# A change to a kernel

A Trainium2 kernel in Tile. Each change is traced through the code before it is run; then its result is given, and at the end why.

## The inputs

From the reference program:

~~~python
D_MODEL = 1024
BATCH = 1
SEQ = 256
DEPTH = 1
M_HEADS = 4
M_HEAD_DIM = 128
M_WIDTH = M_HEADS * M_HEAD_DIM
M_CONV = 4
M_CHUNK = 64
A_HEADS = 8
A_HEAD_DIM = 64
A_WIDTH = A_HEADS * A_HEAD_DIM
MOBA_BLOCK = 256
MOBA_TOPK = 3
Q_BLOCK = 64
ROPE_THETA = 10000.0
D_FF = ((8 * D_MODEL + 3 * 256 - 1) // (3 * 256)) * 256
N_MOD = 6
IN_SPLITS = (M_WIDTH, M_WIDTH, M_WIDTH, M_WIDTH, M_HEADS, M_HEADS, A_WIDTH, A_WIDTH, A_WIDTH, D_MODEL, D_MODEL)
D_IN = 4 * M_WIDTH + 2 * M_HEADS + 3 * A_WIDTH + 2 * D_MODEL
F_GATE_OFFSET = 4 * M_WIDTH + M_HEADS
RMS_EPS = 1e-6
POOL_WINDOWS = (2, 4, 8, 16)
N_POOL_GROUPS = len(POOL_WINDOWS)
POOL_GROUP_DIM = D_MODEL // 8
POOL_WIDTH = N_POOL_GROUPS * POOL_GROUP_DIM
SSD_WIDTH = D_MODEL
SSD_HEAD_DIM = 64
SSD_HEADS = SSD_WIDTH // SSD_HEAD_DIM
SSD_GROUPS = 2
HEADS_PER_GROUP = SSD_HEADS // SSD_GROUPS
SSD_STATE = 128
SSD_CONV = 4
SSD_CHUNK = 128
CONV_DIM = SSD_WIDTH + 2 * SSD_GROUPS * SSD_STATE
PEER_HEADS = 8
D_KEY = 256
def setup_inputs(seed=0):
    out = dict(first_inputs(seed))
    for name, value in second_inputs(seed + 1).items():
        if name != "x":
            out[name + "_2"] = value
    return out
def setup_inputs(seed=0):
    import zlib
    import numpy as np
    out = dict(_drawn_inputs(seed))
    spreads = {}
    factors = {'ada_b': 2.704,
     'norm1_g': 8.0,
     'norm2_g': 7.099,
     'conv_b': 64.0,
     'm_norm_g': 8.0,
     'norm_mix_2': 6.003,
     'norm_ffn_2': 22.064,
     'pool_b_2': 8.0,
     'pool_scale_2': 3.61,
     'conv_b_2': 21.836,
     'd_skip_2': 200.0,
     'ssd_norm_2': 36.118,
     'norm_final_2': 25.711}
    for name, (base, spread) in spreads.items():
        noise = np.random.default_rng([zlib.crc32(name.encode()), seed]).standard_normal(out[name].shape)
        drawn = base * np.exp(spread * noise) if base else spread * noise
        out[name] = jnp.asarray(drawn.astype(out[name].dtype))
    for name, factor in factors.items():
        out[name] = (out[name] * factor).astype(out[name].dtype)
    return out
~~~

## The kernel

This version passes the check below. Parts that the changes do not touch are left out, as marked.

~~~python
from contextlib import ExitStack
import numpy as np
import concourse.bass as bass
import concourse.tile as tile
from concourse import mybir
from concourse._compat import with_exitstack
F32 = mybir.dt.float32
F32R = mybir.dt.float32r
BF = mybir.dt.bfloat16
F16 = mybir.dt.float16
I32 = mybir.dt.int32
U32 = mybir.dt.uint32
AF = mybir.ActivationFunctionType
OP = mybir.AluOpType
AX = mybir.AxisListType
P = 128
T = 256
TE = T + 2
D = 1024
KD = 8
NF = 22
BIG = 1.0e30
TWO_PI = 6.283185307179586
MAGIC = 12582912.0
PI_F = 3.1415925
GSC = 32768.0
PRM = [
    ("ab1", 48), ("ab2", 48), ("n1", 8), ("n2", 8), ("nf", 8), ("nmix", 8), ("nffn", 8), ("nfin", 8),
    ("ssdn", 8), ("bmq", 4), ("bmk", 4), ("bmo", 4), ("baq", 4), ("bak", 4), ("bga", 8), ("bgb", 8),
    ("cw1", 32), ("cb1", 8), ("mng", 4), ("cw2", 48), ("cb2", 12), ("poolb", 4), ("pools", 4), ("dsk", 8),
    ("bif", 1), ("dtb", 1), ("alog", 1),
]
PO = {}
# ... lines 34 to 37 left out
NPRM = _o
CST = [("ident", 128), ("iota", 128), ("invf", 1), ("half_pi", 1)]
CS1 = [("mA", 256), ("tri", 128), ("selr", 512), ("sel4", 512), ("selt", 128), ("rotT", 128)]
CS3 = [("mB", 128), ("invc", 64)]
CO = {}
NCST = []
for _t, _l in enumerate((CST, CS1, CS3)):
    _o = 0
    for _n, _w in _l:
        CO[_n] = (_t, _o, _w)
        _o += _w
    NCST.append(_o)
MIX = [0, 1, 2, 3, 4, 5, 6, 8, 9, 10, 11, 7]
WO2 = [(a, f) for f in MIX for a in range(3)] + [(a, f) for a in range(3, 8) for f in MIX]
@with_exitstack
def two_block_kernel(ctx, tc, I, out, dbg=None):
    nc = tc.nc
    V, S, G, PE = nc.vector, nc.scalar, nc.gpsimd, nc.tensor
    const = ctx.enter_context(tc.tile_pool(name="const", bufs=1))
    ppool = ctx.enter_context(tc.tile_pool(name="pp", bufs=3, space=bass.MemoryType.PSUM))
    spool = ctx.enter_context(tc.tile_pool(name="sp", bufs=5, space=bass.MemoryType.PSUM))
    rawp = ctx.enter_context(tc.tile_pool(name="raw", bufs=4))
    hip = ctx.enter_context(tc.tile_pool(name="hi", bufs=3))
    lop = ctx.enter_context(tc.tile_pool(name="lo", bufs=3))
    hpool = ctx.enter_context(tc.tile_pool(name="hp", bufs=1))
    front = ctx.enter_context(ExitStack())
    smallp = front.enter_context(tc.tile_pool(name="small", bufs=2))
    adap = front.enter_context(tc.tile_pool(name="ada", bufs=2))
    ring = [0]
    def rawt():
        ring[0] += 1
        if ring[0] % 3 == 0 and "back" not in cur:
            return adap.tile([P, 1024], F32, name="ada")
        return rawp.tile([P, 1024], F32, name="raw")
    cur = {}
    tab = {"pre": None, "ops": []}
    def after(ins, prev):
        tc.add_manual_dep(ins.ins, prev.ins.name, mybir.DependencyInfo(
            mybir.DependencyClass.NoSync, mybir.DependencyReason.DATA), reason="issue order")
    def table(name):
        p = S.preload_act_table_set(name)
        for o in tab["ops"] or [tab["pre"]]:
            if o is not None:
                after(p, o)
        tab["pre"], tab["ops"] = p, []
    def lnexp():
        table("natural_log_exp_and_others")
    def silu_set():
        table("silu_and_others")
    def act(*a, **k):
        i = S.activation(*a, **k)
        after(i, tab["pre"])
        tab["ops"].append(i)
        return i
    def pp():
        return ppool.tile([P, 512], F32, name="pp")
    def sp():
        return spool.tile([P, 512], F32, name="sp")
    prm = const.tile([P, NPRM], F32, name="prm")
    cst = [const.tile([P, NCST[0]], F32, name="cst"), None, None]
    xT = const.tile([P, KD, T], F32, name="xT")
    hH = hpool.tile([P, KD, TE], F32R, name="hH")
    hL = hpool.tile([P, KD, TE], F32R, name="hL")
    cur["crow1"] = crow = smallp.tile([P, D], F32, name="crow", bufs=1)
    mod = const.tile([P, 96], F32, name="mod")
    gs = const.tile([P, 4, KD], F32, name="gs")
    ones = const.tile([P, P], F32, name="ones")
    def dma(dst, src):
        tc.keep_in_program_order(nc.sync.dma_start(dst, src))
    p1 = ExitStack()
    q1 = p1.enter_context(tc.tile_pool(name="q1", bufs=1))
    smo = q1.tile([P, 4, T], F32, name="smo")
    vm = q1.tile([P, 2, 512], F32, name="vm")
# ... lines 111 to 115 left out
    eps = const.tile([P, 1], F32, name="eps")
    V.memset(eps, 1e-6)
    eps2 = const.tile([P, 1], F32, name="eps2")
    V.memset(eps2, 1e-12)
    def pc(n, i=0, w=1):
        o, _ = PO[n]
        return prm[:, o + i:o + i + w]
    def cs_(n):
        t, o, w = CO[n]
        return cst[t][:, o:o + w]
# ... lines 126 to 128 left out
    def ada_list(w, ms, kind="g"):
        return [(kind[(i * KD + k) % len(kind)], I["ada%d" % w][m, k], (w, m, k)) for i, m in enumerate(ms) for k in range(KD)]
    def w_items(name, n, mix=(), lo=0, at=None):
        at = at or {}
        for j, a in enumerate(mix):
            at.setdefault(lo + (j * (n - lo)) // len(mix), []).append(a)
        for i in range(n):
            items.append(("w", I[name][i], None))
            items.extend(at.get(i, []))
    late = []
    def front_ada(k):
        if k < KD:
            items.append(("d", I["ada1"][1, k], (1, 1, k)))
            items.append(("d", I["ada1"][0, k], (1, 0, k)))
    for k in range(KD):
        front_ada(k)
        items.append(("w", I["wst"][k], None))
        items.append(("w", I["wst"][8 + k], None))
    items.append(("c", None, None))
    attn = ada_list(1, [2, 3, 4], "d")
    w_items("win", 28, attn[:22], 11)
    w_items("pmo", 8, attn[22:])
    w_items("wout", 8)
    ffn = ada_list(1, [5], "d") + [("c", None, None)] + ada_list(2, [0, 1, 2, 3, 4], "d")
    w_items("wgu", 44, ffn[3:30], 12, {6: ffn[:1], 8: ffn[1:2], 10: ffn[2:3]})
    w_items("wdn", 22, ffn[30:])
    w_items("win2", 24)
    w_items("wout2", 12)
    w_items("wq", 16)
    w_items("edn", 128)
    w_items("eup", 128, [("c", None, None)] + ada_list(2, [5], "d"), 68)
    LA = 2 if 1 else 3
    st = {"pos": 0, "prep": 0}
    held = {}
    def prep(pos):
# ... lines 164 to 167 left out
        while st["prep"] < min(upto, len(items)):
# ... lines 169 to 172 left out
            elif kind == "w":
                raw = rawt()
                dma(raw, ap)
                hi = hip.tile([P, 1024], F32R, name="hi")
                lo = lop.tile([P, 1024], F32R, name="lo")
                cur["hi"] = S.activation(hi, raw, AF.Copy)
                cur["n"] = cur.get("n", 0) + 1
                if cur.get("gp") and cur["n"] % cur["gp"] == 0:
                    G.tensor_tensor(lo, raw, hi.bitcast(F32), OP.subtract)
                else:
                    cur["lo"] = V.tensor_tensor(lo, raw, hi.bitcast(F32), OP.subtract)
                    if cur["n"] < 3:
                        paced(cur["lo"], "mt0")
                held[i] = (hi, lo)
            else:
                raw = rawt()
# ... lines 189 to 191 left out
    def do_ada(kind, raw, info):
# ... lines 193 to 198 left out
        def rest():
            if kind == "g":
                S.activation(raw, raw, AF.Copy, accum_out=mod[:, o:o + 1])
            if k == KD - 1 and (w, m) not in ((1, 0), (1, 1)):
                V.tensor_tensor(mod[:, o - 7:o + 1], mod[:, o - 7:o + 1], pc("ab%d" % w, m * 8, 8), OP.add)
        if kind == "d" or (w, m) == (1, 0):
            flush()
            rest()
        else:
            pending.append(rest)
    pending = []
    def flush():
        while pending:
            pending.pop(0)()
    def ada_run():
        while st["pos"] < len(items) and items[st["pos"]][0] != "w":
            i = st["pos"]
            prep(i)
            flush()
            if items[i][0] != "c":
                do_ada(items[i][0], held.pop(i), items[i][2])
            st["pos"] += 1
    def nxt():
        flush()
        ada_run()
        i = st["pos"]
        prep(i)
        st["pos"] += 1
        return held.pop(i)
    def mcol(w, m, k):
        o = (w - 1) * 48 + m * 8 + k
        return mod[:, o:o + 1]
    def mm3(ps, lh, ll, rh, rl, start, stop):
        m = PE.matmul(ps, lh, rh, start=start, stop=False)
        PE.matmul(ps, lh, rl, start=False, stop=False)
        PE.matmul(ps, ll, rh, start=False, stop=stop)
        return m
    cur["h"] = (hH, hL, T)
    def proj(ps):
        hi, lo = nxt()
        mH, mL, n = cur["h"]
        for k in range(KD):
            b = slice(k * P, (k + 1) * P)
            m = mm3(ps[:, :n], hi[:, b], lo[:, b], mH[:, k, :n], mL[:, k, :n], k == 0, k == KD - 1)
            if k == 0 and lag["wait"]:
                lag["wait"] -= 1
                if lag["wait"] == 0:
                    after(m, lag["mm"])
    lag = {"wait": 0}
    gens = []
    def paced(ins, to="lo"):
        after(ins, cur[to])
        return ins
    def tick():
        if gens:
            try:
                next(gens[0])
            except StopIteration:
                gens.pop(0)
    def drain_gens():
        while gens:
            tick()
    def rstd_of(ps, n, name, bias=None, pool=None):
        pool = pool or smallp
        l = pool.tile([P, T], F32, name="lnt", bufs=1)
        act(l, ps, AF.Ln, bias=eps if bias is None else bias, scale=1.0 / n)
        r = pool.tile([P, T], F32, name=name, bufs=1)
        act(r, l, AF.Exp, scale=-0.5)
        cur["lnt"] = l
        return r
    def sumsq_mm(ps, sq, k, n):
        PE.matmul(ps, ones, sq, start=(k == 0), stop=(k == n - 1))
    def square(src, scale=None):
        sq = smallp.tile([P, T], F32, name="sq", bufs=3)
        if scale is None:
            S.activation(sq, src, AF.Square)
        else:
            S.activation(sq, src, AF.Square, scale=scale)
        return sq
    def make_gs(i, w, msc, gname):
        V.scalar_tensor_tensor(gs[:, i], mod[:, (w - 1) * 48 + msc * 8:][:, :8], 1.0, pc(gname, 0, 8), OP.add, OP.mult)
    def mod_tile(dH, dL, rstd, i, w, msh, k, pool=None, dve=False):
        t = (pool or smallp).tile([P, T], F32, name="mt", bufs=3)
        g, b = gs[:, i, k:k + 1], mcol(w, msh, k)
        cur.setdefault("mt0", V.scalar_tensor_tensor(t, xT[:, k], g, rstd, OP.mult, OP.mult))
        if dve:
            V.tensor_scalar(dH[:, k, :T], t, b, None, op0=OP.add)
        else:
            S.activation(dH[:, k, :T], t, AF.Identity, bias=b)
        V.scalar_tensor_tensor(dL[:, k, :T], t, b, dH[:, k, :T].bitcast(F32), OP.add, OP.subtract)
    def modulate(dH, dL, rstd, i, w, msh, pool=None, dve=False):
        for k in range(KD):
            mod_tile(dH, dL, rstd, i, w, msh, k, pool, dve)
        cur["h"] = (dH, dL, T)
    def residual(emit, w, m, gi, wsh, msh, dH, dL, scale=None, plain=False, post=None, wait=2):
        acc = smallp.tile([P, T], F32, name="acc", bufs=1)
        accp = smallp.tile([P, T], F32, name="accp", bufs=1) if plain else None
# ... lines 296 to 299 left out
        for e in range(8):
# ... lines 301 to 304 left out
            if post is not None:
                src = smallp.tile([P, T], F32, name="mt", bufs=3)
# ... lines 307 to 333 left out
    def load_bias_row(dst, ap):
        dma(dst, bass.AP(tensor=ap.tensor, offset=ap.offset, ap=[[0, P], [1, D]]))
    with p1:
        w1 = p1.enter_context(tc.tile_pool(name="w1", bufs=2))
        cst[1] = q1.tile([P, NCST[1]], F32, name="cst1")
        posr = q1.tile([P, T], I32, name="posr")
        bv = q1.tile([P, D], F32, name="bv")
        wif = q1.tile([P, KD, 64], F32, name="wif")
        def late1():
            load_bias_row(bv, I["bv"])
            dma(cst[0], I["cst0"])
            pa = I["pos"]
            dma(posr, bass.AP(tensor=pa.tensor, offset=pa.offset, ap=[[0, P], [1, T]]))
            dma(wif, I["wif"])
            dma(cst[1], I["cst1"])
        late.insert(0, late1)
        sin_t = q1.tile([P, T], F32, name="sin_t")
        cos_t = q1.tile([P, T], F32, name="cos_t")
        nps = sp()
        sqs = [q1.tile([P, 512], F32, name="sx%d" % k, tag=("rt", "ro", "rin", "E")[k]) for k in range(4)]
# ... lines 354 to 364 left out
        nA = const.tile([16, 1], F32, name="nA")
        act(nA, pc("alog")[0:16], AF.Exp)
        accs = [sp() for _ in range(5)] + [pp()]
        mvs = [pp(), pp()]
        for k in range(KD):
            ada_run()
            mk = mod[:, :16].rearrange("p (m k) -> p m k", k=8)[:, :, k]
            V.tensor_tensor(mk, mk, prm[:, PO["ab1"][0]:][:, :16].rearrange("p (m k) -> p m k", k=8)[:, :, k], OP.add)
            V.scalar_tensor_tensor(gs[:, 0, k:k + 1], mod[:, 8 + k:9 + k], 1.0, pc("n1", k), OP.add, OP.mult)
            mod_tile(hH, hL, r1, 0, 1, 0, k)
            qh, ql = nxt()
            oh, ol = nxt()
            def mv():
                for th in range(2):
                    tb = slice(th * P, th * P + P)
                    mm3(mvs[th], hH[:, k, tb], hL[:, k, tb], oh[:, 512:], ol[:, 512:], k == 0, k == KD - 1)
# ... lines 381 to 384 left out
            for e in range(12):
                hi, lo = (qh, ql) if e < 8 else (oh, ol)
                b = slice((e % 8) * P, (e % 8 + 1) * P)
                o = accs[e // 2][:, (e % 2) * T:(e % 2 + 1) * T]
                PE.matmul(o, hi[:, b], hH[:, k, :T], start=(k == 0 and e % 2 == 0), stop=False, skip_group_check=True)
                PE.matmul(o, hi[:, b], hL[:, k, :T], start=False, stop=False, skip_group_check=True)
                PE.matmul(o, lo[:, b], hH[:, k, :T], start=False, stop=(k == KD - 1 and e % 2 == 1), skip_group_check=True)
            if k < KD - 1:
                mv()
        ada_run()
        wifH = q1.tile([P, KD, 64], F32R, name="wifH")
        wifL = q1.tile([P, KD, 64], F32R, name="wifL")
# ... lines 397 to 401 left out
        li = q1.tile([4, T], F32, name="li")
        fp = q1.tile([4, T], F32, name="fp")
        S.activation(li, gp[0:4, :T], AF.Identity, bias=pc("bif")[0:4])
        S.activation(fp, gp[32:36, :T], AF.Identity, bias=pc("bif")[32:36])
        grow = q1.tile([4, T], F32, name="grow")
        Mrow = q1.tile([4, T], F32, name="Mrow")
        thr = q1.tile([4, T], F32, name="thr")
        Frow = q1.tile([4, T], F32, name="Frow")
        t4 = q1.tile([4, T], F32, name="t4")
        l4 = q1.tile([4, T], F32, name="l4")
        S.activation(t4, fp, AF.Abs)
        act(t4, t4, AF.Exp, scale=-1.0)
        act(l4, t4, AF.Ln, bias=1.0)
        V.scalar_tensor_tensor(l4, fp, 0.0, l4, OP.min, OP.subtract)
        o4 = q1.tile([4, T], F32, name="o4")
# ... lines 417 to 422 left out
        trig = q1.tile([P, 4, T], F32, name="trig", tag="ro")
# ... lines 424 to 432 left out
        for bits in (5, 13, 21):
            c = np.floor(rest * 2.0 ** bits) / 2.0 ** bits
            parts.append(float(c))
            rest -= c
        parts.append(float(rest))
        for c in parts:
            V.scalar_tensor_tensor(ang, k2, -c, ang, OP.mult, OP.add)
# ... lines 440 to 442 left out
        S.activation(aab, ang, AF.Abs)
        act(cos_t, aab, AF.Sin, scale=-1.0, bias=cs_("half_pi"))
        zp = [q1.tile([P, 3 + T], F32, name="zp%d" % i) for i in range(4)]
        for z in zp:
            G.memset(z[:, 0:3], 0.0)
        qk = q1.tile([P, 8, T], F32, name="qk")
        def conv(z, wn, wi, acc):
            S.activation(acc, z[:, 0:T], AF.Copy, scale=pc(wn, wi * 4))
            for j in range(1, 4):
                V.scalar_tensor_tensor(acc, z[:, j:j + T], pc(wn, wi * 4 + j), acc, OP.mult, OP.add)
        for i in range(8):
            z = zp[i % 4]
            S.activation(z[:, 3:], accs[i // 2][:, (i % 2) * T:(i % 2 + 1) * T], AF.Identity,
                         bias=pc("bmq" if i < 4 else "bmk", i % 4))
            acc = w1.tile([P, T], F32, name="acc")
            conv(z, "cw1", i, acc)
            act(qk[:, i], acc, AF.Silu, bias=pc("cb1", i))
        for i in range(4):
            S.activation(smo[:, i], accs[4 + i // 2][:, (i % 2) * T:(i % 2 + 1) * T], AF.Identity, bias=pc("bmo", i))
        def vproj(dst, bo):
            pss = [pp(), pp()]
            for s in range(4):
                hi, lo = nxt()
                for kq in range(2):
                    k = 2 * s + kq
                    b = slice(kq * 512, kq * 512 + 512)
                    for th in range(2):
                        tb = slice(th * P, th * P + P)
                        mm3(pss[th], hH[:, k, tb], hL[:, k, tb], hi[:, b], lo[:, b], k == 0, k == KD - 1)
                tick()
            for th in range(2):
                V.tensor_tensor(dst[:, th], pss[th], bv[:, bo:bo + 512], OP.add)
        hm = q1.tile([P, 4, T], F32, name="hm")
        lnexp()
        def mlstm():
            gcp = sp()
            for sb in range(2):
                PE.matmul(gcp[:, sb * 4:sb * 4 + 4], grow[:, sb * P:(sb + 1) * P], ident[0:4, 0:4], start=True, stop=True)
            gcol = q1.tile([P, 2, 4], F32, name="gcol")
            V.tensor_copy(gcol, gcp[:, :8].rearrange("p (s h) -> p s h", s=2))
            E = q1.tile([P, 4, 384], F32, name="E")
            sel4 = cs_("sel4")
            for hp in range(2):
                mb = sp()
                for j in range(2):
                    h = 2 * hp + j
                    PE.matmul(mb[:, j * T:(j + 1) * T], sel4[0:4, h * P:(h + 1) * P], Mrow, start=True, stop=True)
                for j in range(2):
                    h = 2 * hp + j
                    V.scalar_tensor_tensor(E[:, h, 0:T], mb[:, j * T:(j + 1) * T], gcol[:, 0, h:h + 1], cs_("mA"),
                                           OP.subtract, OP.max)
                    V.scalar_tensor_tensor(E[:, h, T:384], mb[:, j * T + P:(j + 1) * T], gcol[:, 1, h:h + 1],
                                           cs_("mA")[:, :P], OP.subtract, OP.max)
                act(E[:, 2 * hp:2 * hp + 2], E[:, 2 * hp:2 * hp + 2], AF.Exp, scale=-1.0)
                yield
            for h in range(4):
                ss = sp()
# ... lines 500 to 502 left out
                if h % 2:
                    yield
            yield
            act(thr, t4, AF.Exp, scale=-1.0)
            dn = sp()
# ... lines 508 to 511 left out
            da = w1.tile([P, T], F32, name="da", bufs=1)
            S.activation(da, dn[:, :T], AF.Abs)
            V.tensor_tensor(da, da, dn[:, T:], OP.max)
            rd = w1.tile([P, T], F32, name="rd", bufs=1)
            V.reciprocal(rd, da)
            nps = []
            for hp in range(2):
                nm = sp()
                for j in range(2):
                    h = 2 * hp + j
                    PE.matmul(nm[:, j * T:(j + 1) * T], vm[:, 0, h * P:(h + 1) * P], E[:, h, 0:T], start=True, stop=False)
                    PE.matmul(nm[:, j * T + P:(j + 1) * T], vm[:, 1, h * P:(h + 1) * P], E[:, h, T:], start=False, stop=True)
                nps.append(nm)
            yield
            yield
            selr = cs_("selr")
            for hp in range(2):
                rb = sp()
                for j in range(2):
                    h = 2 * hp + j
                    PE.matmul(rb[:, j * T:(j + 1) * T], selr[:, h * P:(h + 1) * P], rd, start=True, stop=True)
                rs = w1.tile([P, 512], F32, name="rs", bufs=3)
                S.activation(rs, rb, AF.Copy)
                V.tensor_tensor(hm[:, 2 * hp:2 * hp + 2].rearrange("p a b -> p (a b)"), nps[hp], rs, OP.mult)
                yield
            for hp in range(2):
                hv = hm[:, 2 * hp:2 * hp + 2].rearrange("p a b -> p (a b)")
                sq = w1.tile([P, 512], F32, name="sq5", tag="rs", bufs=3)
                S.activation(sq, hv, AF.Square)
                ms = sp()
                PE.matmul(ms, ones, sq, start=True, stop=True)
                ln = w1.tile([P, 512], F32, name="ln5", tag="rs", bufs=3)
                act(ln, ms, AF.Ln, scale=1.0 / P, bias=eps)
                act(ln, ln, AF.Exp, scale=-0.5)
                V.tensor_tensor(hv, hv, ln, OP.mult)
                yield
        gens.append(mlstm())
        rin = q1.tile([P, 8, T], F32, name="rin")
        ro = q1.tile([P, 8, T], F32, name="ro")
        cb = cos_t[:, None, :].to_broadcast([P, 2, T])
        sb_ = sin_t[:, None, :].to_broadcast([P, 2, T])
        def rope(i):
            ps = sp()
            PE.matmul(ps, cs_("rotT"), rin[:, i:i + 2].rearrange("p a t -> p (a t)"), start=True, stop=True)
            rt = w1.tile([P, 2, T], F32, name="rot", tag="rs", bufs=3)
            V.tensor_tensor(ro[:, i:i + 2], rin[:, i:i + 2], cb, OP.mult)
            V.tensor_tensor(rt, ps.rearrange("p (a t) -> p a t", a=2), sb_, OP.mult)
            V.tensor_tensor(ro[:, i:i + 2], ro[:, i:i + 2], rt, OP.add)
        for i in range(8):
            ps = pp()
            proj(ps)
            S.activation(rin[:, i], ps[:, :T], AF.Identity, bias=pc("baq" if i < 4 else "bak", i % 4))
            tick()
            if i % 2 == 0 and i:
                rope(i - 2)
        rope(6)
        va = q1.tile([P, 2, 512], F32, name="va")
        vproj(va, 512)
        drain_gens()
        ya = q1.tile([P, 2, 4, T], F32R, name="ya", tag="qk")
        yaH, yaL = ya[:, 0], ya[:, 1]
        identr = q1.tile([P, P], F32R, name="identr")
        S.activation(identr, ident, AF.Copy)
        trir = q1.tile([P, P], F32R, name="trir")
        S.activation(trir, cs_("tri"), AF.Copy)
        def moba():
            P1 = q1.tile([P, 8, T], F32, name="P1", tag="rin")
            P0 = q1.tile([P, 8, P], F32, name="P0", tag="rt")
            nm = q1.tile([P, 16], F32, name="nm")
            sm = q1.tile([P, 16], F32, name="sm")
            for tt in (1, 0):
                ns = (tt + 1) * P
                for c in range(4):
                    if c % 2 == 0:
                        pair = [sp(), sp()]
                        for j in range(2):
                            r = 2 * (c // 2) + j
                            for i, ps in enumerate(pair):
                                rows = slice(64 * i, 64 * i + 64)
                                PE.matmul(ps[:, j * T:j * T + ns], ro[rows, r, tt * P:(tt + 1) * P], ro[rows, 4 + r, :ns],
                                          start=j == 0, stop=False, skip_group_check=True)
                        for ps in pair:
                            PE.matmul(ps.rearrange("p (g s) -> p g s", g=2)[:, :, tt * P:ns], identr,
                                      trir[:, None, :].to_broadcast([P, 2, P]), start=False, stop=True, skip_group_check=True)
                    ps = pair[c % 2]
                    c0 = tt * 8 + c * 2
                    V.tensor_reduce(nm[:, c0:c0 + 2], ps.rearrange("p (g s) -> p g s", g=2)[:, :, :ns], AX.X, OP.max)
                    V.tensor_scalar(nm[:, c0:c0 + 2], nm[:, c0:c0 + 2], -0.125, None, op0=OP.mult)
                    for j in range(2):
                        h = 4 * (c // 2) + 2 * j + c % 2
                        dst = P1[:, h] if tt else P0[:, h]
                        act(dst, ps[:, j * T:j * T + ns], AF.Exp, scale=0.125, bias=nm[:, c0 + j:c0 + j + 1],
                            accum_out=sm[:, c0 + j:c0 + j + 1])
                    if c % 2:
                        yield
            rc = q1.tile([P, 16], F32, name="rc")
            V.reciprocal(rc, sm)
            def norm(hp):
                for h in (2 * hp, 2 * hp + 1):
                    for tt, Pt in enumerate((P0, P1)):
                        c = tt * 8 + 4 * (h // 4) + 2 * (h % 2) + h // 2 % 2
                        V.tensor_scalar(Pt[:, h], Pt[:, h], rc[:, c:c + 1], None, op0=OP.mult)
            norm(0)
            yield
            for hp in range(4):
                ptile = w1.tile([P, 2, 384], F32, name="PT")
                for j in range(2):
                    h = 2 * hp + j
                    tp = sp()
                    PE.transpose(tp[:, 0:P], P0[:, h], ident)
                    PE.transpose(tp[:, P:T], P1[:, h, 0:P], ident)
                    PE.transpose(tp[:, T:384], P1[:, h, P:T], ident)
                    S.activation(ptile[:, j], tp[:, :384], AF.Copy)
                if hp < 3:
                    norm(hp + 1)
                yield
                yp = sp()
                for j in range(2):
                    h = 2 * hp + j
                    PE.matmul(yp[64 * j:64 * j + 64, 0:T], va[:, 0, h * 64:h * 64 + 64], ptile[:, j, 0:T], start=True, stop=False)
                    PE.matmul(yp[64 * j:64 * j + 64, P:T], va[:, 1, h * 64:h * 64 + 64], ptile[:, j, T:], start=False, stop=True)
                S.activation(yaH[:, hp], yp[:, :T], AF.Copy)
                V.tensor_tensor(yaL[:, hp], yp[:, :T], yaH[:, hp].bitcast(F32), OP.subtract)
        gens.append(moba())
        sg = q1.tile([P, 8, 2, T], F32, name="sg")
        ymH = q1.tile([P, 4, T], F32R, name="ymH", tag="vm")
        ymL = q1.tile([P, 4, T], F32R, name="ymL", tag="E")
        def gates(n):
            for h in range(4):
                paced(act(smo[:, h], smo[:, h], AF.Sigmoid), "hi")
                V.scalar_tensor_tensor(hm[:, h], hm[:, h], pc("mng", h), smo[:, h], OP.mult, OP.mult)
                S.activation(ymH[:, h], hm[:, h], AF.Copy)
                V.tensor_tensor(ymL[:, h], hm[:, h], ymH[:, h].bitcast(F32), OP.subtract)
                if h % 2:
                    yield
            for i in range(0, n, 2):
                v = sg[:, i:i + 2, 0]
                paced(act(v, v, AF.Sigmoid), "hi")
                yield
        direct = False
        for n in range(16):
            ab, i = n // 8, n % 8
            if n == 9:
                table("sigmoid_and_others")
                direct = True
                gens.append(gates(8))
            ps = pp()
            proj(ps)
            if direct:
                act(sg[:, i, ab], ps[:, :T], AF.Sigmoid, bias=pc("bgb", i))
            else:
                S.activation(sg[:, i, ab], ps[:, :T], AF.Identity, bias=pc("bga" if ab == 0 else "bgb", i))
            tick()
        drain_gens()
        act(sg[:, 0, 1], sg[:, 0, 1], AF.Sigmoid)
        ada_run()
        mgH = q1.tile([P, 8, T], F32R, name="mgH", tag="rin")
        mgL = q1.tile([P, 8, T], F32R, name="mgL", tag="ro")
        nfe = const.tile([P, KD], F32, name="nfe")
        V.tensor_tensor(nfe, pc("nf", 0, 8), pc("nf", 0, 8), OP.mult)
        V.tensor_scalar(nfe, nfe, 1e-6, None, op0=OP.add)
        for e in range(8):
            ps = pp()
            hi, lo = nxt()
            for j, (yH, yL) in enumerate(((ymH, ymL), (yaH, yaL))):
                for k in range(4):
                    b = slice((j * 4 + k) * P, (j * 4 + k + 1) * P)
                    mm3(ps[:, j * T:(j + 1) * T], hi[:, b], lo[:, b], yH[:, k], yL[:, k], k == 0, k == 3)
            V.tensor_tensor(sg[:, e].rearrange("p a b -> p (a b)"), sg[:, e].rearrange("p a b -> p (a b)"), ps, OP.mult)
            V.tensor_tensor(sg[:, e, 0], sg[:, e, 0], sg[:, e, 1], OP.add)
            S.activation(mgH[:, e], sg[:, e, 0], AF.Copy)
            V.tensor_tensor(mgL[:, e], sg[:, e, 0], mgH[:, e].bitcast(F32), OP.subtract)
        lnexp()
        act(nfe, nfe, AF.Ln)
# ... lines 686 to 690 left out
        o2, _ = residual(lambda ps, e: proj(ps), 1, 2, 1, 1, 3, hH, hL)
        r2 = rstd_of(o2[:, :T], D, "rstd")
    silu_set()
    with ExitStack() as p2:
        fpool = p2.enter_context(tc.tile_pool(name="ff", bufs=1))
        w2 = p2.enter_context(tc.tile_pool(name="w2", bufs=2))
        crow2 = fpool.tile([P, D], F32, name="crow2")
        def late2():
            load_bias_row(crow2, I["cr"][1:2])
            act(crow2, crow2, AF.Silu)
            cur["crow2"] = crow2
        late.append(late2)
        fH = fpool.tile([P, NF, T], F32R, name="fH")
        fL = fpool.tile([P, NF, T], F32R, name="fL")
        nH = fpool.tile([P, KD, T], F32R, name="nH")
        nL = fpool.tile([P, KD, T], F32R, name="nL")
        def prescaled(ps, rstd, name, pool):
            t = pool.tile([P, T], F32, name=name)
            c = pool.tile([P, 1], F32, name=name + "c")
            V.tensor_copy(c, ps[:, T:T + 1])
            V.tensor_tensor(t, ps[:, :T], rstd, OP.mult)
            return t, c
        for f in range(NF):
# ... lines 714 to 717 left out
            s_ = w2.tile([P, T], F32, name="fs")
            fv = w2.tile([P, T], F32, name="fv")
            if f < 4:
                t, c = prescaled(pg, r2, "tg", w2)
                act(s_, t, AF.Silu, bias=c)
                t, c = prescaled(pu, r2, "tu", w2)
                V.scalar_tensor_tensor(fv, t, c, s_, OP.add, OP.mult)
# ... lines 725 to 735 left out
        def down(ps, e):
            for f in range(NF):
                b = e * NF + f
                if b % 8 == 0:
                    cur["s"] = nxt()
                hi, lo = cur["s"]
                c = slice((b % 8) * P, (b % 8 + 1) * P)
                mm3(ps[:, :T], hi[:, c], lo[:, c], fH[:, f], fL[:, f], f == 0, f == NF - 1)
        ada_run()
        flush()
        make_gs(2, 2, 1, "nmix")
        V.tensor_tensor(gs[:, 2], gs[:, 2], pc("nf", 0, 8), OP.mult)
        o2, accp = residual(down, 1, 5, 2, 2, 0, hH, hL, scale=nfe, plain=True, wait=2)
        rb = rstd_of(o2[:, :T], D, "rstd", eps2)
# ... lines 750 to 754 left out
    with ExitStack() as p3:
        q3 = p3.enter_context(tc.tile_pool(name="q3", bufs=1))
        w3 = p3.enter_context(tc.tile_pool(name="w3", bufs=2))
        cst[2] = q3.tile([P, NCST[2]], F32, name="cst2")
        G.dma_start(cst[2], I["cst2"])
        wdt = q3.tile([P, KD, 16], F32, name="wdt")
        G.dma_start(wdt, I["wdt"])
        plw = q3.tile([P, 4, P], F32, name="plw")
        G.dma_start(plw, I["plw"])
        wdtH = q3.tile([P, KD, 16], F32R, name="wdtH")
        wdtL = q3.tile([P, KD, 16], F32R, name="wdtL")
        S.activation(wdtH, wdt, AF.Copy)
        V.tensor_tensor(wdtL, wdt, wdtH.bitcast(F32), OP.subtract)
        nH = q3.tile([P, KD, T], F32R, name="nH")
        nL = q3.tile([P, KD, T], F32R, name="nL")
        mixP = q3.tile([P, 4, 2, T], F32R, name="mixP")
        zp = [q3.tile([P, 3 + T], F32, name="yp%d" % i) for i in range(3)]
        for z in zp:
            G.memset(z[:, 0:3], 0.0)
        up = [q3.tile([P, 16 + T], F32, name="up%d" % i) for i in range(4)]
# ... lines 775 to 779 left out
        dt = q3.tile([16, T], F32, name="dt")
        da_ = q3.tile([16, T], F32, name="da_")
        ea = q3.tile([16, T], F32, name="ea")
        Arow32 = q3.tile([32, T], F32, name="Arow")
        V.memset(Arow32, 0.0)
        Arow = Arow32[0:16]
        dc = q3.tile([16, 1], F32, name="dc")
        V.tensor_tensor(dc, dp[0:16, T:T + 1], pc("dtb")[0:16], OP.add)
        V.tensor_tensor(dt, dp[0:16, :T], rb[0:16], OP.mult)
        S.activation(dt, dt, AF.Identity, bias=dc)
        S.activation(ea, dt, AF.Abs)
        act(ea, ea, AF.Exp, scale=-1.0)
        act(ea, ea, AF.Ln, bias=1.0)
        V.scalar_tensor_tensor(dt, dt, 0.0, ea, OP.max, OP.add)
        V.tensor_scalar(da_, dt, nA, -1.0, op0=OP.mult, op1=OP.mult)
        o16 = q3.tile([16, T], F32, name="o16", tag="ea")
        V.memset(o16, 1.0)
        V.tensor_tensor_scan(Arow, o16, da_, 0.0, OP.mult, OP.add)
        xc = q3.tile([P, 12, T], F32, name="xc")
        cols = q3.tile([P, 2, 2, 16], F32, name="cols")
        xtok = q3.tile([P, 2, D], F32, name="xtok")
        cbT = q3.tile([P, 2, 384], F32, name="cbT")
        ArS = q3.tile([P, 384], F32R, name="ArS")
        id16 = q3.tile([P, 16], F32R, name="id16")
# ... lines 804 to 807 left out
        identr = q3.tile([P, P], F32R, name="identr")
        S.activation(identr, ident, AF.Copy)
        trir = q3.tile([P, P], F32R, name="trir")
        S.activation(trir, cs_("mB"), AF.Copy)
        yv = q3.tile([P, 8, T], F32, name="yv")
        M = q3.tile([P, 16, 384], F32, name="M")
        zc = [0]
        def xtile(i):
# ... lines 816 to 819 left out
            if cur["h"][2] == TE:
                c = w3.tile([P, 1], F32, name="zc")
                V.tensor_copy(c, ps[:, T:T + 1])
                V.tensor_tensor(z[:, 3:], ps[:, :T], rb, OP.mult)
                S.activation(z[:, 3:], z[:, 3:], AF.Identity, bias=c)
            else:
                S.activation(z[:, 3:], ps[:, :T], AF.Copy)
            conv(z, "cw2", i, xc[:, i])
        def xsilu(i):
            return act(xc[:, i], xc[:, i], AF.Silu, bias=pc("cb2", i))
        cp = sp()
        for a, src in enumerate((dt, Arow)):
# ... lines 832 to 840 left out
        for i in (8, 9, 10, 11):
# ... lines 842 to 846 left out
            for h in range(4 * i - 32, 4 * i - 28):
                ab = sp()
                se = id16[:, h:h + 1].to_broadcast([P, P])
                PE.matmul(ab[:, :384], se, ArS, start=True, stop=False, skip_group_check=True)
                PE.matmul(ab.rearrange("p (g s) -> p g s", g=2)[:, :, :P], identr, trir[:, None, :].to_broadcast([P, 2, P]),
                          start=False, stop=True, skip_group_check=True)
                paced(act(M[:, h, :T], ab[:, :T], AF.Exp, bias=cols[:, 1, 0, h:h + 1]), "hi")
                act(M[:, h, T:], ab[:, T:384], AF.Exp, bias=cols[:, 1, 1, h:h + 1])
        def ytr(hp):
            ps = sp()
            for sb in range(2):
                PE.transpose(ps[:, sb * P:(sb + 1) * P], xc[:, hp, sb * P:(sb + 1) * P], ident)
            paced(V.tensor_tensor(xtok[:, :, hp * P:(hp + 1) * P].rearrange("p s (h c) -> p s h c", h=2),
                                  ps[:, :T].rearrange("p (s h c) -> p s h c", s=2, h=2),
                                  cols[:, 0, :, 2 * hp:2 * hp + 2].unsqueeze(3).to_broadcast([P, 2, 2, 64]), OP.mult))
        def ymix(hp):
            yp = sp()
            for j in range(2):
                h = 2 * hp + j
                PE.matmul(yp[64 * j:64 * j + 64, :T], xtok[:, 0, h * 64:h * 64 + 64], M[:, h, 0:T], start=True, stop=False)
            for j in range(2):
                h = 2 * hp + j
                PE.matmul(yp[64 * j:64 * j + 64, P:T], xtok[:, 1, h * 64:h * 64 + 64], M[:, h, T:], start=False, stop=True)
            paced(V.scalar_tensor_tensor(yv[:, hp], xc[:, hp], pc("dsk", hp), yp[:, :T], OP.mult, OP.add))
        def poolg(i):
            u = up[i]
            w = 2 << i
            prev = u
            for lv in range(i + 1):
                s_ = w3.tile([P, 16 + T], F32, name="win%d" % lv)
                lo_ = (2 << lv) - 1
                sh = 1 << lv
                paced(V.tensor_tensor(s_[:, lo_:], prev[:, lo_:], prev[:, lo_ - sh:16 + T - sh], OP.add))
                prev = s_
            mx = w3.tile([P, T], F32, name="mx")
# ... lines 882 to 885 left out
        def pool_out(i, mx):
            pl = sp()
            PE.matmul(pl[:, :T], plw[:, i], mx, start=True, stop=True)
            V.tensor_scalar(pv[:, i], pl[:, :T], pc("poolb", i), pc("pools", i), op0=OP.add, op1=OP.mult)
            S.activation(mixP[:, i, 0], pv[:, i], AF.Copy)
            V.tensor_tensor(mixP[:, i, 1], pv[:, i], mixP[:, i, 0].bitcast(F32), OP.subtract)
        pv = q3.tile([P, 4, T], F32, name="pv")
        def rescale(k, prev):
            after(V.scalar_tensor_tensor(xT[:, k], xT[:, k], pc("nf", k), rstdf, OP.mult, OP.mult), prev)
        def ptile(i):
            ps = pp()
            proj(ps)
            S.activation(up[i][:, 16:], ps[:, :T], AF.Copy)
        ptile(0)
        silu_set()
        for i in (8, 9, 10, 11):
            paced(xsilu(i), "hi")
        pool_out(0, poolg(0))
        ptile(1)
# ... lines 905 to 910 left out
        for i in range(8):
            xtile(i)
            xsilu(i)
            m = M[:, 2 * i:2 * i + 2]
            paced(V.tensor_tensor(m, m, cbT[:, i // 4:i // 4 + 1].to_broadcast([P, 2, 384]), OP.mult))
            if i > 0:
                ytr(i - 1)
            if i > 1:
                ymix(i - 2)
        for i in (2, 3):
# ... lines 921 to 924 left out
            else:
                ymix(7)
                mixS = q3.tile([P, 8, 2, T], F32R, name="mixS", tag="M")
            pool_out(i, poolg(i))
        nps = sp()
        ya_ = smallp.tile([P, T], F32, name="accp", bufs=1)
        for i in range(8):
            ps = pp()
            proj(ps)
            sz = w3.tile([P, T], F32, name="sz")
            act(sz, ps[:, :T], AF.Silu)
            rescale(i, V.tensor_tensor(yv[:, i], yv[:, i], sz, OP.mult))
            sq = square(yv[:, i])
            S.activation(mixS[:, i, 0], yv[:, i], AF.Copy, scale=pc("ssdn", i))
            V.scalar_tensor_tensor(mixS[:, i, 1], yv[:, i], pc("ssdn", i), mixS[:, i, 0].bitcast(F32), OP.mult, OP.subtract)
            if i == 0:
                V.tensor_copy(ya_, sq)
# ... lines 942 to 949 left out
        def out2(ps, e):
# ... lines 951 to 959 left out
            for a, f in run:
                b = WO2.index((a, f))
                if b % 8 == 0:
                    cur["s"] = nxt()
                hi, lo = cur["s"]
                c = slice((b % 8) * P, (b % 8 + 1) * P)
                m_ = mixS[:, f] if f < 8 else mixP[:, f - 8]
                o = ob["ps"][a][:, :T] if f < 8 else ob["ps"][a][:, T:]
                PE.matmul(o, hi[:, c], m_[:, 0], start=f == 0, stop=False, skip_group_check=True)
                PE.matmul(o, hi[:, c], m_[:, 1], start=False, stop=False, skip_group_check=True)
                PE.matmul(o, lo[:, c], m_[:, 0], start=False, stop=f in (7, 11), skip_group_check=True)
        ada_run()
        flush()
        make_gs(3, 2, 4, "nffn")
        o2, _ = residual(out2, 2, 2, 3, 2, 3, hH, hL, post=rs3)
    front.close()
    cur["back"] = True
    wp = ctx.enter_context(tc.tile_pool(name="wp", bufs=1))
    W = [wp.tile([P, 64, T], F32, name="W0"), None]
    i1d = wp.tile([P, T, 2], F16, name="i1d")
    i2d = wp.tile([P, T, 2], F16, name="i2d")
    gd = [wp.tile([P, T, 2], F16, name="gd%d" % j) for j in range(2)]
    iob = wp.tile([P, P], F16, name="iob")
    V.tensor_copy(iob, cs_("iota"))
    def dblock(n2):
        ps = pp()
        proj(ps)
        act(W[n2 // 64][:, n2 % 64], ps[:, :T], AF.Gelu)
    with ExitStack() as p4:
        q4 = p4.enter_context(tc.tile_pool(name="q4", bufs=1))
        w4 = p4.enter_context(tc.tile_pool(name="w4", bufs=1))
        keys = q4.tile([P, 2, 8, P], F32, name="keys")
        G.dma_start(keys, I["keys"])
        qT = q4.tile([P, 16, T], F32, name="qT")
        se = [[q4.tile([P, P], F32, name="se%d%d" % (tt, hf)) for hf in range(2)] for tt in range(2)]
        gat = [q4.tile([P, 8, 16], F32, name="gat%d" % tt) for tt in range(2)]
        def topk(hq, tt):
# ... lines 997 to 999 left out
            for hf in range(2):
                s_ = w4.tile([P, 4, P], F32, name="s%d" % hf)
# ... lines 1002 to 1006 left out
                v = w4.tile([P, 4, 16], F32, name="v%d" % hf)
                x = w4.tile([P, 4, 16], U32, name="x%d" % hf)
                for h in range(4):
                    paced(V.max(v[:, h, 0:8], s_[:, h]))
                    paced(V.max_index(x[:, h, 0:8], v[:, h, 0:8], s_[:, h]))
                    paced(V.match_replace(s_[:, h], v[:, h, 0:8], s_[:, h], -3.0e38))
# ... lines 1013 to 1015 left out
                xf = w4.tile([P, 4, 16], F16, name="xf%d" % hf)
# ... lines 1017 to 1019 left out
            cand = w4.tile([P, 4, 16, 16], F32, name="cand")
# ... lines 1021 to 1023 left out
            ts_ = w4.tile([P, 4, 16], F32, name="ts_")
            po = w4.tile([P, 4, 16], U32, name="po")
# ... lines 1026 to 1033 left out
            for hf in range(2):
                ju = w4.tile([P, 64], U32, name="ju")
# ... lines 1036 to 1040 left out
                jf = w4.tile([P, 64, 2], F16, name="jf")
                V.tensor_copy(jf, ju.unsqueeze(2).to_broadcast([P, 64, 2]))
                eq = w4.tile([P, 64, 8, 2], F16, name="eq")
# ... lines 1044 to 1052 left out
            su = w4.tile([P, 4], F32, name="su")
# ... lines 1054 to 1057 left out
            if hq == 1:
# ... lines 1059 to 1063 left out
                gr = w4.tile([P, P], F32, name="gr")
# ... lines 1065 to 1070 left out
        nH = q4.tile([P, KD, T], F32R, name="nH")
        nL = q4.tile([P, KD, T], F32R, name="nL")
        for i in range(16):
            ps = pp()
            proj(ps)
            if i < 4:
                c = w4.tile([P, 1], F32, name="qc", bufs=2)
# ... lines 1078 to 1099 left out
    wp1 = ctx.enter_context(tc.tile_pool(name="wp1", bufs=1))
    W[1] = wp1.tile([P, 64, T], F32, name="W1")
    q5 = ctx.enter_context(tc.tile_pool(name="q5", bufs=2))
    GT = 8
    def gstage(hf):
        for g0 in range(0, T, GT):
            tsl = slice(g0, g0 + GT)
            A = q5.tile([P, GT, 64, 2], F16, name="A")
# ... lines 1108 to 1110 left out
            B = q5.tile([P, 2, GT, 32, 2], F16, name="B")
# ... lines 1112 to 1125 left out
    def wsplit(n2):
        src = W[n2 // 64][:, n2 % 64:n2 % 64 + 4]
        out = []
        for j in range(2):
            if n2 == 0:
                wH, wL = (q5.tile([P, 2, T], F32R, name="w" + t, tag=t) for t in "AB")
            elif j == 0:
                wHL = hpool.tile([P, 2, 4, T], F32R, name="wHL", tag="hH" if n2 % 8 == 0 else "hL")
# ... lines 1134 to 1148 left out
        for _ in range(3 if n2 % 4 == 0 else 2):
# ... lines 1150 to 1158 left out
        def sigmoid():
            for j in range(8):
                b = slice(j * P, (j + 1) * P)
                after(V.reciprocal(e[:, b], e[:, b]), cur["lo"])
                yield
            V.tensor_tensor(c, c, e, OP.mult)
# ... lines 1165 to 1173 left out
    def half(tag):
        return q5.tile([P, 512], F32R, name="xr", tag=tag)
# ... lines 1176 to 1202 left out
    def grow():
        g = mod[:, 48 + 40:48 + 48]
        g2 = q5.tile([P, 16], F32R, name="g2", tag="A")
# ... lines 1206 to 1218 left out
    def umm(qs, hl, w, n2, prev=None):
        (hi, lo), (wH, wL) = hl, w[n2 % 4]
        m = None
        for i, (l, u) in enumerate(((wH, hi), (wL, hi), (wH, lo))):
            for q in qs:
                a, b = q // 2, slice((q % 2) * 512, (q % 2) * 512 + 512)
                m = PE.matmul(oacc[q], l[:, a * P:(a + 1) * P], u[:, b], start=n2 == 0 and i == 0,
                              stop=n2 == 127 and i == 2, skip_group_check=True)
                if prev is not None:
                    after(m, prev)
                    prev = None
        return m
    NLAST = 3
# ... lines 1232 to 1240 left out
        for _ in range(3 - n2 % 2):
# ... lines 1242 to 1254 left out
    ss = q5.tile([P, 8], F32, name="ss", tag="B")
# ... lines 1256 to 1276 left out
def _layout(inputs):
    f = np.float32
    a = {k: np.asarray(v) for k, v in inputs.items()}
    def cols(v):
        return np.asarray(v).reshape(-1, P).T
    def slabs(w):
        k, n = w.shape
        return np.ascontiguousarray(w.reshape(k // P, P, n // P, P).transpose(2, 1, 0, 3))
    prm = np.zeros((P, NPRM), f)
    def put(n, v):
        o, w = PO[n]
        prm[:v.shape[0], o:o + w] = v
    win = a["w_in"][0]
    b_in = a["b_in"][0]
    M = 512
# ... lines 1292 to 1318 left out
    def cput(n, v):
        t, o, w = CO[n]
        cst[t][:v.shape[0], o:o + w] = v
# ... lines 1322 to 1329 left out
    cput("invf", np.tile(f(10000.0) ** (-half), 4)[:, None].astype(f))
# ... lines 1331 to 1347 left out
    def ada(w):
        return np.ascontiguousarray(w.reshape(D, 6, KD, P).transpose(1, 2, 3, 0))
    def vslab(w):
        return w.reshape(4, 2, P, 512).transpose(0, 2, 1, 3)
    def full(w):
        return slabs(w).reshape(-1, P, 1024)
    def flat(w, order=None):
        b = slabs(w).transpose(0, 2, 1, 3)
        b = b.reshape(-1, P, P) if order is None else np.stack([b[e, f] for e, f in order])
        return np.ascontiguousarray(b.reshape(-1, 8, P, P).transpose(0, 2, 1, 3)).reshape(-1, P, 1024)
# ... lines 1358 to 1374 left out
    C = np.ascontiguousarray
# ... lines 1376 to 1390 left out
def _trace(nc, arrays, debug=False):
    I = {}
    for name, v in arrays.items():
        I[name] = nc.dram_tensor("in_" + name, v.shape, mybir.dt.from_np(v.dtype), kind="ExternalInput").ap()
    out = nc.dram_tensor("out_0", (T, D), F32, kind="ExternalOutput").ap()
    dbg = nc.dram_tensor("dbg_0", (P, KD, T), F32, kind="ExternalOutput").ap() if debug else None
    with tile.TileContext(nc, schedule_with_timeline_sim=True) as tc:
        two_block_kernel(tc, I, out, dbg)
def kernel(**inputs):
    import concourse.bacc as _bacc
    from concourse.bass_utils import run_bass_kernel_spmd as _run
    arrays = _layout(inputs)
    nc = _bacc.Bacc("TRN2", target_bir_lowering=False, num_devices=1)
    _trace(nc, arrays)
    r = _run(nc, [{"in_" + k: v for k, v in arrays.items()}], core_ids=[0])
    got = r.results[0]["out_0"]
    return np.ascontiguousarray(got).reshape(1, T, D)
~~~

## The check

Each version is built for the chip and then run in the instruction-level simulator with its race detector on. The run must end, and the outputs must be finite and agree with the reference within bounds. A version can fail by a data race, a semaphore race, a deadlock, NaN or inf, wrong values, a read of memory that it has not written, or a refusal by the build. The simulator fills memory that was never written with NaN and refuses most reads of bytes that still belong to an earlier tile. Tile gives a tile its slot at its first write; tiles of one tag take their slots in the order in which the code first writes them, while other ready work may be reordered; a deadlock over slots is found when the kernel is built. The race detector takes semaphore waits and drains, with what follows from them, as order. Queue order serves between TensorE's matmuls and transposes, except in the row-tile case below; on another engine it does not order a compute instruction's write after an earlier compute instruction's read, whatever the distance. It also counts as data races, when nothing orders them, two engines on one PSUM bank and 32-partition quadrant, reads included; two matmuls from different row tiles of one tiling mode into one bank and quadrant; and two Pool instructions in which different Q7 cores both read or both write the same 16 partitions, the cores being counted from each operand's start partition. A wait on an engine's compute instruction covers its earlier compute instructions. Most reads of SBUF or PSUM bytes last written under another tensor's name are refused, padding included.

## Change 1, to the kernel above

~~~diff
--- before.py
+++ after.py
@@ -146,7 +146,7 @@
         items.append(("w", I["wst"][8 + k], None))
     items.append(("c", None, None))
     attn = ada_list(1, [2, 3, 4], "d")
-    w_items("win", 28, attn[:22], 11)
+    w_items("win", 28, attn[:22], 13)
     w_items("pmo", 8, attn[22:])
     w_items("wout", 8)
     ffn = ada_list(1, [5], "d") + [("c", None, None)] + ada_list(2, [0, 1, 2, 3, 4], "d")
@@ -469,7 +469,8 @@
                     for th in range(2):
                         tb = slice(th * P, th * P + P)
                         mm3(pss[th], hH[:, k, tb], hL[:, k, tb], hi[:, b], lo[:, b], k == 0, k == KD - 1)
-                tick()
+                for _ in range(2 - s // 2 if bo else 1):
+                    tick()
             for th in range(2):
                 V.tensor_tensor(dst[:, th], pss[th], bv[:, bo:bo + 512], OP.add)
         hm = q1.tile([P, 4, T], F32, name="hm")
@@ -561,13 +562,13 @@
             ps = pp()
             proj(ps)
             S.activation(rin[:, i], ps[:, :T], AF.Identity, bias=pc("baq" if i < 4 else "bak", i % 4))
-            tick()
+            for _ in range(1 + (i > 3)):
+                tick()
             if i % 2 == 0 and i:
                 rope(i - 2)
         rope(6)
+        drain_gens()
         va = q1.tile([P, 2, 512], F32, name="va")
-        vproj(va, 512)
-        drain_gens()
         ya = q1.tile([P, 2, 4, T], F32R, name="ya", tag="qk")
         yaH, yaL = ya[:, 0], ya[:, 1]
         identr = q1.tile([P, P], F32R, name="identr")
@@ -611,8 +612,10 @@
                     for tt, Pt in enumerate((P0, P1)):
                         c = tt * 8 + 4 * (h // 4) + 2 * (h % 2) + h // 2 % 2
                         V.tensor_scalar(Pt[:, h], Pt[:, h], rc[:, c:c + 1], None, op0=OP.mult)
-            norm(0)
-            yield
+            for hp in range(4):
+                norm(hp)
+                if hp % 2:
+                    yield
             for hp in range(4):
                 ptile = w1.tile([P, 2, 384], F32, name="PT")
                 for j in range(2):
@@ -622,8 +625,6 @@
                     PE.transpose(tp[:, P:T], P1[:, h, 0:P], ident)
                     PE.transpose(tp[:, T:384], P1[:, h, P:T], ident)
                     S.activation(ptile[:, j], tp[:, :384], AF.Copy)
-                if hp < 3:
-                    norm(hp + 1)
                 yield
                 yp = sp()
                 for j in range(2):
@@ -633,10 +634,11 @@
                 S.activation(yaH[:, hp], yp[:, :T], AF.Copy)
                 V.tensor_tensor(yaL[:, hp], yp[:, :T], yaH[:, hp].bitcast(F32), OP.subtract)
         gens.append(moba())
+        vproj(va, 512)
         sg = q1.tile([P, 8, 2, T], F32, name="sg")
         ymH = q1.tile([P, 4, T], F32R, name="ymH", tag="vm")
         ymL = q1.tile([P, 4, T], F32R, name="ymL", tag="E")
-        def gates(n):
+        def gates():
             for h in range(4):
                 paced(act(smo[:, h], smo[:, h], AF.Sigmoid), "hi")
                 V.scalar_tensor_tensor(hm[:, h], hm[:, h], pc("mng", h), smo[:, h], OP.mult, OP.mult)
@@ -644,26 +646,15 @@
                 V.tensor_tensor(ymL[:, h], hm[:, h], ymH[:, h].bitcast(F32), OP.subtract)
                 if h % 2:
                     yield
-            for i in range(0, n, 2):
-                v = sg[:, i:i + 2, 0]
-                paced(act(v, v, AF.Sigmoid), "hi")
-                yield
-        direct = False
+        table("sigmoid_and_others")
+        gens.append(gates())
         for n in range(16):
             ab, i = n // 8, n % 8
-            if n == 9:
-                table("sigmoid_and_others")
-                direct = True
-                gens.append(gates(8))
             ps = pp()
             proj(ps)
-            if direct:
-                act(sg[:, i, ab], ps[:, :T], AF.Sigmoid, bias=pc("bgb", i))
-            else:
-                S.activation(sg[:, i, ab], ps[:, :T], AF.Identity, bias=pc("bga" if ab == 0 else "bgb", i))
+            act(sg[:, i, ab], ps[:, :T], AF.Sigmoid, bias=pc("bga" if ab == 0 else "bgb", i))
             tick()
         drain_gens()
-        act(sg[:, 0, 1], sg[:, 0, 1], AF.Sigmoid)
         ada_run()
         mgH = q1.tile([P, 8, T], F32R, name="mgH", tag="rin")
         mgL = q1.tile([P, 8, T], F32R, name="mgL", tag="ro")
~~~

### Trace

1. The hunks in order.
 - `w_items("win", 28, attn[:22], 13)`: moves the first position of the 22 `ada` items. Touches the `raw` and `ada` tags.
 - `vproj`: a tick count per `s`, 2, 2, 1, 1 when `bo` is nonzero. Touches whatever the running generator touches.
 - Attention q/k loop: two ticks for `i > 3`. Touches `mlstm` (tags `rs`, `E`, the `sp` banks).
 - `drain_gens()` moves ahead of `va`, and `vproj(va, 512)` moves after `gens.append(moba())`.
 - `moba`: all four `norm` calls come before the transposes. Touches `P0`, `P1`, `rc`.
 - `gates` loses its `sg` part. The sigmoid table is loaded before the 16 projections, and each one writes `sg[:, i, ab]` by Sigmoid. The trailing Sigmoid on `sg[:, 0, 1]` goes.

2. Item order. `lo + (j * (n - lo)) // len(mix)` with lo = 13 gives 13 + 15j//22. First trips: 13, 13, 14, 15, 15, 16. Middle, j = 11: 13 + 7 = 20. Last, j = 21: 13 + 14 = 27, the last `win` item, so `items.extend(at.get(i, []))` reaches all 22. `attn[22:]` still follows in `pmo`. The gaps hold 2, 1, 2, 1 items; before (11 + 17j//22) they held 2, 1, 1 and so on. Any two consecutive gaps hold at most 3 in both. Raw slots are 4 `raw` plus 2 `ada`. `prep` is partly left out, so its exact reach is not visible; its printed bound is `LA = 2`. The `w` items are taken by 8 projections, 4 `vproj` steps and 16 gate projections, 28 in the same order, so each slab still meets its consumer. The (1, 2) modulation columns are consumed only in `residual`, after all of these.

3. Ticks of `mlstm`. Visible yields: two in the E loop, two at `if h % 2`, one after it, two after `nps`, two in the `selr` loop, two in the last loop, which is 11; call 12 ends it. The q/k loop gives 4 + 4·2 = 12 calls. Lines left out inside `mlstm` could hold more, yet `drain_gens()` runs right after `rope(6)`, so the generator is finished there either way.
 Can a doubled tick exhaust `sp` (5 slots) or `rs` (3)? Across yields only the two `nm` tiles stay live; `rb` and one rope `ps` make at most 4 in use. `rs`, `sq5`, `ln5` and `rot` are each consumed before their own yield or return. No slot wait can turn back on itself here.

4. Does `moba` read `va` before it is written? The generator is appended, then `vproj(va, 512)` ticks it. `V.tensor_tensor(dst[:, th], pss[th], ...)` is emitted after the four `s` trips, so every tick of `vproj` precedes the write. Calls: s = 0 two, s = 1 two, s = 2 one, s = 3 one, total 6. Yields of `moba`: tt = 1 gives 1 and 2, tt = 0 gives 3 and 4; then `rc`, norm(0), norm(1), yield 5; norm(2), norm(3), yield 6. Call 6 stops there. The first `va` read, `va[:, 0, h * 64:...]`, comes after yield 7, in call 8, which is the second tick of the gate loop. `va` is written by then, under its own name. The count leaves a margin of one call.

5. Tags used earlier than before. `P1` takes tag `rin`; its first write is the Exp in call 1. The last reads of `rin` are in `rope(6)`, emitted before. `P0` takes `rt`, whose visible earlier holder is `sx0` from the start of the kernel. `ya` takes `qk`, first written in call 8; `qk`'s users belong to the prologue and `mlstm`, drained. `identr` and `trir` are written before `gens.append(moba())`. `sg` is created after `vproj`, and the six calls never touch it.

6. PSUM during `vproj`. `pss` holds 2 of 3 `pp` banks, open as accumulation groups over the four trips, while `moba` takes pairs from `sp`. These are different banks, so the `start` flags of the scores clear nothing in `pss`. The scores use row tiles 0–63 and 64–127, but `for i, ps in enumerate(pair)` puts each in its own bank. The mask matmul into each bank uses all rows, as it did in the same text before; it and the half-row matmuls share a bank, but they are not two row tiles of one tiling mode. DVE reads and ScalarE reads of a pair bank are separate tensor accesses that Tile serializes.
 Peak `sp` use: one pair, freed by its Exps, plus the next pair: 4 of 5.

7. Table order. The Trainium skill's ScalarE page warns that a function absent from the active set writes wrong values without a fault. Is an Exp left after `table("sigmoid_and_others")`? All `moba` Exps lie in calls 1 to 4, inside `vproj`. `table` does `for o in tab["ops"]: after(p, o)`, covering every Exp since `lnexp()`, and each Sigmoid gets `after(i, tab["pre"])`. Later `moba` work on ScalarE is Copy, which that page lists as filler in every set. `lnexp()` returns before `act(nfe, nfe, AF.Ln)`. Had `vproj` given only 3 calls, an Exp would have fallen behind the switch; it gives 6. All these edges point backward in emission order on one engine, so no cycle arises.

8. `norm` order. All `dst` and `accum_out` writes precede `V.reciprocal(rc, sm)`, which covers 16 columns: tt·8 + c·2 + j, with c and j in range, fills 0–15. Each head is normalized once for hp = 0..3, before its transpose at the same `hp`. `norm` takes `hp` as a parameter, so the outer loop variable cannot leak in. Removing `norm(hp + 1)` leaves no head unscaled or scaled twice.

9. Gates. The new activation computes Sigmoid(ps + bias), with `bga` for ab = 0 and `bgb` for ab = 1. The removed pieces were Identity with the same bias, then Sigmoid: for ab = 0 in `gates`, for (0, 1) after the loop, and directly for the rest. Each of the 16 entries now gets exactly one Sigmoid. The output is fp32 SBUF from PSUM, legal for ScalarE.
 Ticks in the loop: calls 7 to 10 of `moba`, call 11 ends it, then three calls finish `gates`: 8 of 16. `ymH` takes `vm` and `ymL` takes `E`, whose `mlstm` readers are drained. `smo` and `hm` were written earlier. `paced(..., "hi")` points at an already emitted Copy.

10. Later holders. `mgH` (tag `rin`) and `mgL` (tag `ro`) come after the final `drain_gens()`, so all reads of `P1` and `ro` are emitted before them. No tile grows, so space is unchanged.

11. Weighing. The riskiest new access is the `va` read in `moba` while `vproj` itself drives the generator; it is closed by the two `yield`s under `if hp % 2` plus the one after the `ptile` copies, against six calls. The table switch is closed by the same count. A remaining doubt is the reach of `prep` with the denser `ada` items. The forecast is a pass.

Verdict before the run: it passes the check (chance of passing: 89 in 100).

### Result

The version passed the check. It also gave the right result on a Trainium2 chip.

## Why change 1 passed

A near version read memory that it had not written, or went out of bounds:

~~~text
RuntimeError: Attempt to read data for sbuf tensor va_1208 (id: 176) accessed memory that's uninitialized
~~~

From that version to this one:

~~~diff
--- before.py
+++ after.py
@@ -470,5 +470,5 @@
                         tb = slice(th * P, th * P + P)
                         mm3(pss[th], hH[:, k, tb], hL[:, k, tb], hi[:, b], lo[:, b], k == 0, k == KD - 1)
-                for _ in range(2):
+                for _ in range(2 - s // 2 if bo else 1):
                     tick()
             for th in range(2):
~~~

The easiest break is `va`. Its only write, `V.tensor_tensor(dst[:, th], pss[th], bv[:, bo:bo + 512], OP.add)`, is emitted after the four `s` trips, while `moba`, which reads `va`, is already in `gens` and is advanced by those trips.

With `range(2 - s // 2 if bo else 1)` and `bo` = 512 the trips make 2, 2, 1, 1 calls, six in all. `moba` yields four times in the scores, twice in `for hp in range(4): norm(hp)`, and a seventh time after the first `ptile` copies. The `yp` matmul on `va[:, 0, h * 64:h * 64 + 64]` is emitted in call 8, the second tick of the gate loop, after the write.

The near version's `range(2)` makes eight calls inside `vproj`. Call 8 emits the read before any write of `va` exists, so Tile has no write to make it wait for. The message names `va_1208` as uninitialized, which fits exactly. The rule is the code's emission order together with the check's rule against reading unwritten memory.

Four calls or more also put every `moba` Exp before `table("sigmoid_and_others")`. A run with fewer is not run.

The trace in hindsight. The forecast was right. Step 4 decided it: six calls in `vproj`, seven yields of `moba` up to the first `ptile`, first `va` read in call 8. The near version's eight calls and its message fit that count.

Recounted: 13 + 15j//22 ends at 27; `mlstm` shows 11 yields against 12 calls; the gate loop needs 8 of its 16 ticks.

Step 2 rested on the left-out body of `prep`, and steps 3 and 5 on left-out lines of `mlstm`. The pass settles, for this version, the doubt in step 11 over `prep` with denser `ada` items.

To carry over. When a generator is advanced from inside a routine that produces one of its inputs, count the advances made before the producing write is emitted, and compare them with the yields ahead of the generator's first read.
